# A change to a kernel

A Trainium2 kernel in raw Bass. Each change is traced through the code before it is run; then its result is given, and at the end why.

## The inputs

From the reference program:

~~~python
D_MODEL = 1024
BATCH = 1
SEQ = 256
DEPTH = 2
N_MIXERS = 2
POOL_WINDOWS = (2, 4, 8, 16)
N_POOL_GROUPS = len(POOL_WINDOWS)
POOL_GROUP_DIM = D_MODEL // N_POOL_GROUPS
HEAD_DIM = 64
N_HEADS = D_MODEL // HEAD_DIM
DIL_CONFIGS = ((128, 1), (512, 4), (2048, 16))
N_DIL_GROUPS = len(DIL_CONFIGS)
ATTN_WIDTH = N_HEADS * HEAD_DIM
QKV_WIDTH = N_DIL_GROUPS * 3 * ATTN_WIDTH
D_FF = 2816
MACARON_WEIGHT = 0.5
ALPHA = (2.0 * DEPTH) ** 0.25
BETA = (8.0 * DEPTH) ** -0.25
LN_EPS = 1e-5
MASK_VALUE = -1e30
CTX_LEN = 256
GRID_W = 64
EPS = 1e-6
N_MOD = 9
FNET_GROUPS = 4
FNET_GROUP_DIM = 128
FNET_DIM = FNET_GROUPS * FNET_GROUP_DIM
NA_HEADS = 8
NA_HEAD_DIM = 64
NA_DIM = NA_HEADS * NA_HEAD_DIM
NA_KH = 8
NA_KW = 16
AB_IN_DIM = FNET_DIM + 3 * NA_DIM
AB_OUT_DIM = FNET_DIM + NA_DIM
MLA_HEADS = 8
MLA_NOPE = 128
MLA_ROPE = 64
MLA_V = 128
MLA_Q_RANK = 384
MLA_KV_RANK = 128
MLA_IN_DIM = MLA_Q_RANK + MLA_KV_RANK + MLA_ROPE
ROPE_BASE = 10000.0
Q_BLOCK = 128
def setup_inputs(seed=0):
    out = dict(first_inputs(seed))
    for name, value in second_inputs(seed + 1).items():
        if name != "x":
            out[name + "_2"] = value
    return out
def setup_inputs(seed=0):
    import zlib
    import numpy as np
    out = dict(_drawn_inputs(seed))
    spreads = {}
    factors = {'norm_g_2': 8.0,
     'ab_rpb_2': 8.0,
     'mla_g_q_2': 8.0,
     'mla_g_kv_2': 24.094,
     'final_g_2': 7.884}
    for name, (base, spread) in spreads.items():
        noise = np.random.default_rng([zlib.crc32(name.encode()), seed]).standard_normal(out[name].shape)
        drawn = base * np.exp(spread * noise) if base else spread * noise
        out[name] = jnp.asarray(drawn.astype(out[name].dtype))
    for name, factor in factors.items():
        out[name] = (out[name] * factor).astype(out[name].dtype)
    return out
~~~

## The kernel

This version passes the check below. Parts that the changes do not touch are left out, as marked.

~~~python
from contextlib import ExitStack
import numpy as np
import concourse.bass as bass
from concourse import mybir
F32 = mybir.dt.float32
F32R = mybir.dt.float32r
ALU = mybir.AluOpType
ACT = mybir.ActivationFunctionType
AX_X = mybir.AxisListType.X
P = 128
S = 256
D = 1024
DC = D // P
F = 2816
FC = F // P
DEPTH = 2
ALPHA = (2.0 * DEPTH) ** 0.25
LN_EPS = 1e-5
# ... lines 19 to 29 left out
GRID_W = 64
GRID_H = S // GRID_W
RPB_H, RPB_W = 15, 31
UNIT = 2048
RAW_SLOTS = 4
# ... lines 35 to 40 stand in the diff
        return self
    activation = tensor_tensor = tensor_scalar = scalar_tensor_tensor = tensor_copy = op
# ... lines 43 to 47 left out
    def wait_ge(self, sem, n):
        if sem is not None and self.seen.get(sem.name, 0) < n:
            self.seen[sem.name] = n
            self.e.wait_ge(sem, n)
# ... lines 52 to 58 left out
    def mark(self, name, *events, by=1):
        self.count[name] = self.count.get(name, 0) + by
        for event in events:
            self.value[event] = (name, self.count[name])
        return self.sem.get(name), by
    def at(self, *event):
        if not self.wet:
            return None, 0
        name, n = self.value[event]
        return self.sem[name], n
class Attention:
    def __init__(self, k, tag, items, begin, keys, bufs, groups, alone=(7,)):
        self.tag, self.items, self.begin, self.keys, self.groups = tag, items, begin, keys, groups
# ... lines 72 to 76 left out
        at = (2 * i + j) % 8
        return self.k.m["soft"][:, what, at:at + 1]
    def diagonal(self, i, j):
        at = (2 * i + j) % 4
# ... lines 81 to 87 left out
        self.use = {}
# ... lines 89 to 108 left out
    def gain(self, name, i):
        c = self.col[name] + i
        return self.m["cols"][:, c:c + 1]
    def ps(self, *key):
        return self.m["banks"][self.use[key]]
    def tok(self):
        return self.m["tmp"][:, :].rearrange("p (s t d) -> p s t d", s=2, t=2)
    def tmp_chunks(self):
        return self.m["tmp"][:, :].rearrange("p (d t) -> p d t", d=DC)
# ... lines 118 to 150 left out
        tmp, work, lat, const = self.m["tmp"], self.m["work"], self.m["latent"], self.m["const"]
        hi, lo = (lat[:, i * 768:(i + 1) * 768].rearrange("p (c t) -> p c t", c=3) for i in range(2))
# ... lines 153 to 166 left out
class Pe:
    def __init__(self, k, e):
        self.k, self.m, self.q, self.mark, self.at = k, k.m, Line(e), k.marks.mark, k.marks.at
# ... lines 170 to 174 left out
        self.norming = None
    def bank(self, *key, alone=None):
        b = alone
        if b is None:
            b = self.ring.pop(0)
            self.ring.append(b)
        if not self.k.marks.wet:
            self.k.use[key] = b
        if b in self.user:
            self.q.wait_ge(*self.at("free", self.user[b]))
        self.user[b] = key
        return self.m["banks"][b]
    def take(self, src, parts=None):
# ... lines 188 to 198 left out
    def mm(self, out, lhs, rhs, start=True, stop=True, *events):
        done = self.q.e.matmul(out, lhs, rhs, start=start, stop=stop)
        if events:
            done.then_inc(*self.mark("product", *events))
# ... lines 203 to 206 left out
    def transpose(self, out, in_, *events):
        n = in_.shape[0]
        done = self.q.e.transpose(out, in_, self.m["ident"][0:n, 0:n])
        if events:
            done.then_inc(*self.mark("product", *events))
    def accumulate(self, hi, lo, out, n_k, x, events, order=None, midway=None):
        for i, c in enumerate(order or range(n_k)):
            if i == n_k // 2 and midway:
                midway()
            x_c = x(c)
            for j, o in enumerate(out):
                w = min(P, hi.shape[2] - j * P)
                self.mm3(o[0:w], (hi[:, c, j * P:j * P + w], lo[:, c, j * P:j * P + w]), x_c,
                         i == 0, i == n_k - 1, *(events[j] if i == n_k - 1 else ()))
    def inputs(self, epoch, t0, n):
        hi, lo = self.m["in_hi"], self.m["in_lo"]
        def chunk(c):
            for s in range(t0 // S, (t0 + n) // S):
# ... lines 225 to 231 stand in the diff
            unit, hi, lo = self.take(view[:, :, c0:c0 + width])
            keys = [(*tag, c0 // P + i) for i in range((width + P - 1) // P)]
# ... lines 234 to 246 stand in the diff
                        midway=self.advance)
        events = [[("full", keys[0])], [("full", keys[1]), ("used", unit)]]
        self.accumulate(hi, lo, [b[:, S:2 * S] for b in banks], DC, self.inputs(epoch, S, S), events)
    def advance(self):
# ... lines 251 to 254 left out
        self.norming = (name, step + 1) if step < 2 else None
    def mean(self, name, s, total):
        ps = self.bank("mean", name, s)
        self.q.wait_ge(*self.at("ones"))
        self.q.wait_ge(*self.at("total", name, s))
        self.mm(ps[:, 0:S], self.m["mean_w"][:, :], total, True, True, ("full", ("mean", name, s)))
# ... lines 261 to 264 left out
        layer, n, half = self.halves.pop(0)
# ... lines 266 to 291 left out
        ps = self.bank("cols")
# ... lines 293 to 295 left out
    def ffn(self, i, epoch, out_norm, both_norm=None):
# ... lines 297 to 302 left out
        for g, (first, last) in enumerate(self.k.groups(n)):
# ... lines 304 to 324 left out
            streams = n == 2 * S and last == FC
            for d0 in range(0, DC - 2 if streams else DC, 2):
                keys = [("down", i, g, d0), ("down", i, g, d0 + 1)]
                banks = [self.bank(*key) for key in keys]
                for f0, f1 in parts:
                    unit, hi, lo = self.take(down[:, f0:f1, d0 * P:d0 * P + 2 * P])
                    if i == 3 and d0 == 0 and f1 == last:
                        self.mean("ctx", 1, self.m["tmp"][:, S:2 * S])
                    for d in range(2):
                        events = ([("full", keys[d])] if f1 == last else []) + ([("used", unit)] if d else [])
                        for f in range(f0, f1):
                            self.q.wait_ge(*self.at("h", i, f))
                            self.mm3(banks[d][:, 0:n],
# ... lines 338 to 351 stand in the diff
        units = [self.take(down[:, f0:f1, (DC - 2) * P:]) for f0, f1 in parts]
        for s in BOTH:
            keys = [("down", i, g, DC - 2, s), ("down", i, g, DC - 1, s)]
            banks = [self.bank(*key) for key in keys]
            for (f0, f1), (unit, hi, lo) in zip(parts, units):
# ... lines 357 to 364 left out
                if s == 1 and f0 == first:
                    self.norming = (both_norm, 0)
                    self.advance()
        self.advance()
    def first_products(self, gate, up):
# ... lines 370 to 378 stand in the diff
        self.mean("lat", 0, self.m["tmp"][:, 0:S])
# ... lines 380 to 392 stand in the diff
        self.project(("pool_in",), a["pool_w_in"][0], D, self.inputs(epoch, 0, S), S, backwards=True)
        unit, hi, lo = self.take(a["pool_w_group"][0].rearrange("g (c p) e -> p (g c) e", p=P))
        for e in reversed(range(DC)):
# ... lines 396 to 398 left out
            for c in (2 * g, 2 * g + 1):
                events = [("full", ("pool_y", e))] + ([("used", unit)] if e == 0 else [])
                self.mm3(ps[:, 0:S], (hi[:, c, j:j + P], lo[:, c, j:j + P]), (h_hi[:, c, :], h_lo[:, c, :]),
                         c % 2 == 0, c % 2 == 1, *(events if c % 2 else ()))
# ... lines 403 to 410 stand in the diff
            if step < len(items):
                scores(items[step], self.bank("scores", tag, step), ("full", ("scores", tag, step)))
# ... lines 413 to 452 left out
        rows = self.m["tmp"][:, 0:2048].rearrange("p (t n) -> p t n", t=n_tiles)
# ... lines 454 to 458 left out
                               *([("full", ("rows", tag, c))] if t == n_tiles - 1 else ()))
    def value_rows(self, tag, w_dram, x, n_tiles):
        n_k, n = w_dram.shape[0] // P, w_dram.shape[1]
        view = w_dram.rearrange("(k p) n -> p k n", p=P)
        width = min(UNIT // n_k, 512, n)
        for c0 in range(0, n, width):
# ... lines 465 to 472 left out
                    events = [("full", ("v", *tag, c0, t))] + ([("used", unit)] if t == n_tiles - 1 else [])
                    self.mm(ps[:, 0:width], xl[:, tok], hi[:, c, :], False, c == n_k - 1,
                            *(events if c == n_k - 1 else ()))
    def dilated_mixer(self, epoch):
# ... lines 477 to 501 left out
        for hq in range(HEADS // 4):
            for g in range(DIL_GROUPS):
                for which in range(3):
                    c0 = (g * 3 + which) * D + hq * quad
                    if which < 2:
                        self.project(("qk", hq, g, which), w_qkv[:, c0:c0 + quad], quad, x, S)
                    else:
                        self.value_rows(("dil", hq, g), w_qkv[:, c0:c0 + quad], x, 2)
                    self.attend_slot(att, slot, scores, values)
                    slot += 1
# ... lines 512 to 519 stand in the diff
        x = self.inputs(epoch, 0, n)
        uT, qT, kT, v = self.k.na_buffers()
# ... lines 522 to 547 left out
        for place, (name, i, c0) in enumerate(self.k.na_units()):
# ... lines 549 to 607 left out
        unit, hi, lo = self.take(view[:, :, D - 2 * P:])
# ... lines 609 to 619 left out
        ps = self.bank("sum", name)
# ... lines 621 to 624 left out
    def mla_mixer(self, epoch):
# ... lines 626 to 637 left out
        ps = self.bank("kr")
        self.mm(ps[:, 0:n], b["dup"], b["kr"][0:ROPE, :], True, True, ("full", ("kr",)))
        ps = self.bank("kr_turned")
# ... lines 641 to 659 left out
        unit, hi, lo = self.take(a["mla_w_uk_2"][0].rearrange("(k p) n -> p k n", p=P))
# ... lines 661 to 677 left out
            h = item[1]
            return [b["v"][:, c, h * P:(h + 1) * P] for c in range(4)]
# ... lines 680 to 686 stand in the diff
            ps = self.bank("out", d)
            x = self.m["x"][:, d, 0:S]
            self.transpose(ps[:, 0:P], x[:, 0:P])
            self.transpose(ps[:, P:2 * P], x[:, P:2 * P], ("full", ("out", d)))
# ... lines 691 to 705 stand in the diff
        self.fourier_na_mixer("rA")
        self.ffn(5, "rB", None, "rC")
# ... lines 708 to 711 left out
class Act:
    def __init__(self, k, e):
        self.k, self.m, self.q, self.mark, self.at = k, k.m, Line(e), k.marks.mark, k.marks.at
        self.taken = self.split = self.place = 0
        self.norming = None
        self.tmp_free, self.stat_free, self.h_free, self.in_free = [], [], [], []
        self.chunk_free = {}
        self.x = {}
    def free(self, events):
        for event in events:
            self.q.wait_ge(*self.at(*event))
    def take(self, ahead=SPLIT_SLOTS):
# ... lines 724 to 737 left out
        name, layer, i, shift, step = self.norming
# ... lines 739 to 748 left out
        self.norming = (name, layer, i, shift, step + 1) if step < 2 else None
    def root(self, name, s, t0, n=S, silu_next=False):
        v, y = (self.m["stat"][:, i, t0:t0 + n] for i in range(2))
        self.q.wait_ge(*self.at("variance", name, s))
        self.q.e.activation(y, v, ACT.Ln).then_inc(*self.mark("log", ("log", name, s)))
        self.q.wait_ge(*self.at("log", name, s))
        self.q.e.activation(y, y, ACT.Exp, scale=-0.5).then_inc(*self.mark("root", ("rough_root", name, s)))
        if silu_next:
            self.q.e.preload_act_table_set("silu_and_others")
    def rms_chunks(self, name, layer, shift, s, chunks):
        tmp, tok = self.k.tmp_chunks(), slice(s * S, s * S + S)
        for d in chunks:
# ... lines 761 to 763 left out
            self.q.e.activation(self.m["in_hi"][:, d, tok], tmp[:, d, tok], ACT.Identity, bias=sh).then_inc(
                *self.mark("in_hi", ("in_hi", name, d, s)))
    def feed_norm(self, name, d, streams):
# ... lines 767 to 771 left out
        self.q.e.activation(self.k.tmp_chunks()[:, d, t0:t0 + n], self.m["x"][:, d, t0:t0 + n],
                            ACT.Square).then_inc(
            *self.mark("squared", *(("x_square", name, d, s) for s in streams)))
    def residual(self, events, norm, d, streams):
        for s, event in zip(streams, events):
# ... lines 777 to 782 stand in the diff
        for d in range(DC):
            self.x[s, d] = ("x", name, d)
            if s == 0:
                self.q.wait_ge(*self.at("x", name, d))
                self.q.e.activation(self.m["in_hi"][:, d, 0:S], self.m["x"][:, d, 0:S], ACT.Copy).then_inc(
                    *self.mark("in_hi", ("in_hi", name, d, 0)))
        self.tmp_free = self.tmp_free + [("full", ("ctx" if s else "x", DC - 1))]
    def columns(self):
        ps, cols = self.k.ps("cols"), self.m["cols"]
# ... lines 792 to 795 left out
        c0 = self.k.col["c_2"]
# ... lines 797 to 799 left out
        self.stat_free = [("full", ("cols",))]
    def ffn(self, i, out_norm, streams=(0,), both=None):
# ... lines 802 to 804 left out
        for g, (first, last) in enumerate(self.k.groups(n)):
            for f0 in range(first, last, 2):
# ... lines 807 to 819 left out
                for f in (f0, f0 + 1):
# ... lines 821 to 827 left out
                    self.q.e.activation(h_hi[:, f - first, :], h32, ACT.Copy).then_inc(
# ... lines 829 to 836 left out
            by_stream = n == 2 * S and last == FC
            for d0 in range(0, DC - 2 if by_stream else DC, 2):
                for f0, f1 in parts:
# ... lines 840 to 848 stand in the diff
                self.take(SPLIT_SLOTS - 1)
# ... lines 850 to 857 left out
        self.chunk_free = {}
# ... lines 859 to 867 left out
    def first_products(self):
        self.take(2)
        self.layer_norm("ln5", 5, split=False, meanwhile=lambda: self.take(1), feed="lat")
        self.root("lat", 0, 0, silu_next=True)
        self.rms_chunks("r40", 0, 0, 0, range(DC))
# ... lines 873 to 907 stand in the diff
            self.chunk_free = {}
    def project(self, n_out, evacuate, backwards=False):
        width = min(2 * P, n_out)
        for c0 in sorted(range(0, n_out, width), reverse=backwards):
            self.take(SPLIT_SLOTS)
            for j in range((width + P - 1) // P):
                evacuate(c0 // P + j)
    def pool_mixer(self):
# ... lines 916 to 918 left out
        def keep(d):
            self.q.wait_ge(*self.at("full", ("pool_in", d)))
            self.free(self.tmp_free)
            self.q.e.activation(padded[:, d, pad:pad + S], self.k.ps("pool_in", d)[:, 0:S], ACT.Copy).then_inc(
                *self.mark("pool_u", ("free", ("pool_in", d))))
            if d % 2:
                g = d // 2
                stat = self.m["stat"][:, g % 2, :].rearrange("p (d t) -> p d t", d=2)
                self.q.wait_ge(*self.at("mixed32", g))
                self.free(self.h_free)
                self.q.e.activation(h_hi[:, 2 * g:2 * g + 2, :], stat, ACT.Copy).then_inc(
                    *self.mark("mixed_hi", ("mixed_hi", g)))
        self.project(D, keep, backwards=True)
        self.in_free = [("full", ("pool_in", 1))]
        self.take()
        for e in reversed(range(DC)):
# ... lines 935 to 938 left out
            self.q.e.activation(t, self.k.ps("pool_y", e)[:, 0:S], ACT.Copy,
                                scale=self.k.gain("pool_scale", e)).then_inc(
                *self.mark("pool_y", ("free", ("pool_y", e))))
            self.q.wait_ge(*self.at("free", ("pool_y", e)))
# ... lines 943 to 949 stand in the diff
        buf, exps = self.k.attention_buffers()
        for step in range(len(items) + 3):
            if step < len(items):
                n = keys(items[step])
                p = exps[step % 3][:, 0:n]
                src = p if biased(items[step]) else self.k.ps("scores", tag, step)[:, 0:n]
                neg, total = (m["soft"][:, i, step % 4:step % 4 + 1] for i in (1, 2))
# ... lines 957 to 959 left out
                self.q.e.activation(p, src, ACT.Exp, bias=neg, scale=scale, accum_out=total).then_inc(
# ... lines 961 to 996 left out
            self.q.e.activation(self.m["in_hi"][:, chunk0 + c, 0:n], self.k.ps("rows", tag, c)[:, 0:n],
                                ACT.Copy).then_inc(*self.mark("in_hi", ("in_hi", name, chunk0 + c, 0)))
        self.tmp_free = [("full", ("rows", tag, n_chunks - 1))]
    def value_rows(self, tag, k_rows, n, n_tiles, dst):
        width = min(UNIT // (k_rows // P), 512, n)
        for c0 in range(0, n, width):
# ... lines 1003 to 1009 left out
    def dilated_mixer(self):
# ... lines 1011 to 1015 left out
            self.q.e.activation(self.m["in_hi"][:, chunk, tok], self.k.ps("attended", "dil", chunk)[:, 0:S],
                                ACT.Copy).then_inc(*self.mark("in_hi", ("in_hi", "dil_rows", chunk, 1)))
        slot = -9
        for hq in range(HEADS // 4):
            qT, kT, v = self.k.dilated_buffers(hq)
            for g in range(DIL_GROUPS):
                self.h_free = entry_free if hq < 2 else [("full", ("scores", "dil", 4 * hq - 5, 1))]
                for which, dst, factor in ((0, qT, HEAD ** -0.5), (1, kT, 1.0)):
                    def keep(c, key=("qk", hq, g, which), dst=dst, factor=factor, g=g):
                        self.q.wait_ge(*self.at("full", (*key, c)))
                        self.free(self.h_free)
                        self.q.e.activation(dst[:, g, c, :], self.k.ps(*key, c)[:, 0:S], ACT.Copy,
                                            scale=factor).then_inc(*self.mark("kept", ("free", (*key, c))))
# ... lines 1029 to 1037 left out
        self.tmp_free = self.h_free = [("values", "dil", 15)]
        def add(d):
# ... lines 1040 to 1043 left out
            self.free([self.x[0, d - 2]] if d > 1 else [])
            self.free(self.stat_free)
# ... lines 1046 to 1051 stand in the diff
    def fourier_na_mixer(self):
        n = 2 * S
# ... lines 1054 to 1056 left out
        def attended(c):
            self.free(self.in_free)
            self.q.e.activation(self.m["in_hi"][:, 4 + c, 0:n], self.k.ps("attended", "na", c)[:, 0:n],
                                ACT.Copy).then_inc(*self.mark("in_hi", ("in_hi", "na_rows", 4 + c, 0)))
# ... lines 1061 to 1091 left out
            self.q.e.activation(self.m["in_hi"][:, g, 0:n], self.k.ps("four", g)[:, 0:n], ACT.Copy).then_inc(
                *self.mark("in_hi", ("in_hi", "na_rows", g, 0)))
# ... lines 1094 to 1097 left out
        self.tmp_free = [("full", ("four", 3))]
# ... lines 1099 to 1117 left out
        squares = self.m["work"][:, 7680:12288]
        def keep(key, dst, ps, sem, event):
            self.q.wait_ge(*self.at("full", key))
            self.q.e.activation(dst, ps, ACT.Copy).then_inc(*self.mark(sem, ("free", key), event))
# ... lines 1122 to 1144 left out
        key = ("mla_kr", 0)
# ... lines 1146 to 1171 left out
        self.tmp_free = [("full", ("v", "mla", 512, 3)), ("latent_lo", "kv", 0)]
# ... lines 1173 to 1180 left out
        self.root(name, 0, 0, silu_next=True)
        self.rms_chunks(name, layer, shift, 0, range(DC))
        self.stat_free = self.tmp_free = [("in", name, DC - 1, 0)]
# ... lines 1184 to 1214 left out
class Dve:
    def __init__(self, k, e):
        self.k, self.m, self.q, self.mark, self.at = k, k.m, Line(e), k.marks.mark, k.marks.at
# ... lines 1218 to 1221 left out
        self.norming = None
        self.tmp_free, self.stat_free, self.h_free, self.in_free = [], [], [], []
        self.x = {}
    def free(self, events):
        for event in events:
            self.q.wait_ge(*self.at(*event))
    def take(self, ahead=SPLIT_SLOTS):
# ... lines 1229 to 1267 left out
        layer, n, half = self.halves.pop(0)
# ... lines 1269 to 1278 left out
        name, layer, i, shift, scale, step = self.norming
# ... lines 1280 to 1293 left out
        self.norming = (name, layer, i, shift, scale, step + 1) if step < 2 else None
# ... lines 1295 to 1299 left out
        self.q.e.scalar_tensor_tensor(self.m["gain"][:, :, :], self.m["mod"][:, layer, scale * DC:scale * DC + DC, :],
                                      1.0, norm_g, ALU.add, ALU.mult).then_inc(*self.mark("gain", ("gain", name)))
    def variance(self, name, s, key, factor, eps, t0, n=S):
        v = self.m["stat"][:, 0, t0:t0 + n]
        self.q.wait_ge(*self.at("full", key))
        self.free(self.stat_free)
        self.q.e.tensor_scalar(v, self.k.ps(*key)[:, 0:n], factor, eps, ALU.mult, ALU.add).then_inc(
            *self.mark("variance", ("variance", name, s), ("free", key)))
    def newton(self, name, s, t0, n=S):
# ... lines 1309 to 1315 left out
        self.q.e.scalar_tensor_tensor(y, t, 1.5, y, ALU.add, ALU.mult).then_inc(
            *self.mark("newton", ("root", name, s)))
    def rms_chunks(self, name, norm, layer, shift, s, chunks):
        tmp, tok = self.k.tmp_chunks(), slice(s * S, s * S + S)
        y = self.m["stat"][:, 1, tok]
        chunks = list(chunks)
        for i, d in enumerate(chunks):
            g = self.m["gain"][:, d, s:s + 1]
            self.q.wait_ge(*self.at("root", norm, s))
            self.q.wait_ge(*self.at("gain", norm))
            self.q.wait_ge(*self.at("full", ("mean", norm, s)))
            self.q.e.scalar_tensor_tensor(tmp[:, d, tok], self.m["x"][:, d, tok], g, y, ALU.mult, ALU.mult).then_inc(
# ... lines 1328 to 1331 left out
    def rms_low(self, name, layer, shift, s, d):
        o, hi, lo = (v[:, d, s * S:s * S + S] for v in (self.k.tmp_chunks(), self.m["in_hi"], self.m["in_lo"]))
        sh = self.m["mod"][:, layer, shift * DC + d, s:s + 1]
        self.q.wait_ge(*self.at("in_hi", name, d, s))
        self.free(self.in_free)
        self.q.e.scalar_tensor_tensor(lo, o, sh, hi.bitcast(F32), ALU.add, ALU.subtract).then_inc(
            *self.mark("in_lo", ("in", name, d, s)))
    def feed_norm(self, name, d, streams):
# ... lines 1340 to 1353 stand in the diff
        if d == 0:
            return
        total = tmp[:, 0, t0:t0 + n]
        for s in streams:
            self.q.wait_ge(*self.at("x_square", name, d, s))
            self.q.wait_ge(*self.at("sum", name, d - 1, s) if d > 1 else self.at("x_square", name, 0, s))
        events = [("sum", name, d, s) for s in streams]
        if d == DC - 1:
            events += [("total", name, s) for s in streams]
# ... lines 1363 to 1373 stand in the diff
        self.q.wait_ge(*self.at("mod", layer, 2 * slot + 1))
        for s in streams:
# ... lines 1376 to 1380 left out
            self.q.e.scalar_tensor_tensor(x, p, gate, x, ALU.mult, ALU.add).then_inc(*self.mark("x_added", *events))
# ... lines 1382 to 1384 left out
    def setup(self):
        m = self.m
        self.q.e.memset(m["ones"][:, :], 1.0).then_inc(*self.mark("filled"))
        self.q.e.memset(m["mean_w"][:, :], 1.0 / D).then_inc(*self.mark("filled", ("ones",)))
# ... lines 1389 to 1400 left out
        self.tmp_free = self.tmp_free + [("full", (key, DC - 1))]
    def first_low(self, d):
        x, hi, lo = (self.m[n][:, d, 0:S] for n in ("x", "in_hi", "in_lo"))
        self.q.wait_ge(*self.at("in_hi", "x0", d, 0))
        self.q.e.tensor_tensor(lo, x, hi.bitcast(F32), ALU.subtract).then_inc(*self.mark("in_lo", ("in", "x0", d, 0)))
    def ffn(self, i, out_norm, streams=(0,), gated=None, both=None):
# ... lines 1407 to 1409 left out
        for g, (first, last) in enumerate(self.k.groups(n)):
# ... lines 1411 to 1481 left out
    def first_products(self):
# ... lines 1483 to 1485 left out
        self.variance("lat", 0, ("mean", "lat", 0), 1.0, RMS_EPS, 0)
        self.newton("lat", 0, 0)
        self.rms_chunks("r40", "lat", 0, 0, 0, range(DC))
# ... lines 1489 to 1540 stand in the diff
            self.take()
            for j in range((width + P - 1) // P):
                if evacuate:
                    evacuate(c0 // P + j)
# ... lines 1545 to 1584 left out
        self.project(D, window, backwards=True)
        self.in_free = [("full", ("pool_in", 1))]
        self.tmp_free = [("mixed32", 0)]
# ... lines 1588 to 1590 left out
            self.q.e.tensor_tensor(h_lo[:, DC + e, :], self.m["stat"][:, 2 + e % 2, 0:S],
                                   h_hi[:, DC + e, :].bitcast(F32), ALU.subtract).then_inc(
                *self.mark("pool_lo", ("pool_lo", e)))
# ... lines 1594 to 1941 left out
def build_program(nc, a, out):
    with ExitStack() as ctx:
        place = [nc.sbuf_base + (-nc.sbuf_base) % 64]
        def at(name, shape, dtype, offset):
            return nc.alloc_sbuf_tensor_at(name, shape, dtype, offset=offset)
# ... lines 1947 to 1986 left out
        k.marks.begin(lambda name: ctx.enter_context(nc.semaphore(name)))
# ... lines 1988 to 2046 left out
def build(nc, shapes):
# ... lines 2048 to 2050 left out
    a["scratch"] = nc.dram_tensor("rpb_rows", (NA_HEADS * RPB_H, GRID_W, P), F32, kind="Internal").ap()
# ... lines 2052 to 2068 left out
~~~

## The check

Each version is built for the chip and then run in the instruction-level simulator with its race detector on. The run must end, and the outputs must be finite and agree with the reference within bounds. A version can fail by a data race, a semaphore race, a deadlock, NaN or inf, wrong values, a read of memory that it has not written, or a refusal by the build. The simulator fills memory that was never written with NaN and refuses most reads of bytes that still belong to an earlier tile. The race detector takes semaphore waits and drains, with what follows from them, as order. Queue order serves between TensorE's matmuls and transposes, except in the row-tile case below; on another engine it does not order a compute instruction's write after an earlier compute instruction's read, whatever the distance. It also counts as data races, when nothing orders them, two engines on one PSUM bank and 32-partition quadrant, reads included; two matmuls from different row tiles of one tiling mode into one bank and quadrant; and two Pool instructions in which different Q7 cores both read or both write the same 16 partitions, the cores being counted from each operand's start partition. A wait on an engine's compute instruction covers its earlier compute instructions. Most reads of SBUF or PSUM bytes last written under another tensor's name are refused, padding included.

## Change 1, to the kernel above

~~~diff
--- before.py
+++ after.py
@@ -35,6 +35,7 @@
 SPLIT_SLOTS = 3
 H_CHUNKS = 24
 FAR = 1e32
+PILOT = DC // 2
 BOTH = (0, 1)
 class Dry:
     def op(self, *args, **kwargs):
@@ -225,7 +226,7 @@
                 self.q.wait_ge(*self.at("in", epoch, c, s))
             return hi[:, c, t0:t0 + n], lo[:, c, t0:t0 + n]
         return chunk
-    def project(self, tag, w_dram, n_out, x, n, backwards=False, order=None, epoch=None):
+    def project(self, tag, w_dram, n_out, x, n, backwards=False, order=None, epoch=None, pilot=None):
         view = w_dram.rearrange("(k p) n -> p k n", p=P)
         width = min(2 * P, n_out)
         for c0 in sorted(range(0, n_out, width), reverse=backwards):
@@ -234,13 +235,14 @@
             if self.norming and n == 2 * S:
                 self.start_product(unit, hi, lo, epoch, keys)
             else:
-                self.product(unit, hi, lo, hi.shape[1], x, n, keys, order)
-    def product(self, unit, hi, lo, n_k, x, n, keys, order=None):
+                self.product(unit, hi, lo, hi.shape[1], x, n, keys, order,
+                             (lambda: self.pilot(pilot)) if pilot and c0 == PILOT * P else None)
+    def product(self, unit, hi, lo, n_k, x, n, keys, order=None, midway=None):
         banks = [self.bank(*key) for key in keys]
         events = [[("full", key)] for key in keys]
         events[-1].append(("used", unit))
         self.accumulate(hi, lo, [b[:, 0:n] for b in banks], n_k, x, events, order,
-                        self.advance if self.norming else None)
+                        self.advance if self.norming else midway)
     def start_product(self, unit, hi, lo, epoch, keys):
         banks = [self.bank(*key) for key in keys]
         self.accumulate(hi, lo, [b[:, 0:S] for b in banks], DC, self.inputs(epoch, 0, S), [(), ()],
@@ -338,14 +340,15 @@
                                      (hi[:, f - f0, d * P:d * P + P], lo[:, f - f0, d * P:d * P + P]),
                                      (h_hi[:, f - first, :], h_lo[:, f - first, :]),
                                      f == first, f == last - 1, *(events if f == f1 - 1 else ()))
-                    if f1 == last and d0 == DC - 2 and out_norm:
-                        self.mean(out_norm, 0, self.mean_total(out_norm))
+                    if out_norm and out_norm[0:2] == "ln":
+                        if f0 == first and d0 == PILOT:
+                            self.pilot(out_norm)
+                    elif f1 == last and d0 == DC - 2 and out_norm:
+                        self.mean(out_norm, 0, self.m["tmp"][:, 0:S])
                     if d0 < DC - 2:
                         self.tick()
             if streams:
                 self.down_by_stream(i, g, first, last, down, both_norm)
-    def mean_total(self, name):
-        return self.k.tmp_chunks()[:, 0, S:2 * S] if name[0:2] == "ln" else self.m["tmp"][:, 0:S]
     def down_by_stream(self, i, g, first, last, down, both_norm):
         h_hi, h_lo = self.k.h_views(2 * S)
         parts = [(first, last - 7), (last - 7, last)]
@@ -370,9 +373,9 @@
         context, latents = self.inputs("r40", S, S), self.inputs("r40", 0, S)
         units = [self.take(gate[:, :, 0:2 * P])]
         banks = [[self.bank("gate", 4, 0), self.bank("gate", 4, 1)]]
-        self.accumulate(*units[0][1:], [b[:, S:2 * S] for b in banks[0]], DC, context, [(), ()])
+        self.accumulate(*units[0][1:], [b[:, S:2 * S] for b in banks[0]], DC, context, [(), ()],
+                        midway=lambda: self.moments("ln5"))
         self.point("mixer", 4)
-        self.variance("ln5")
         units.append(self.take(up[:, :, 0:2 * P]))
         banks.append([self.bank("up", 4, 0), self.bank("up", 4, 1)])
         self.accumulate(*units[1][1:], [b[:, S:2 * S] for b in banks[1]], DC, context, [(), ()])
@@ -380,13 +383,28 @@
         for name, (unit, hi, lo), taken in zip(("gate", "up"), units, banks):
             events = [[("full", (name, 4, 0))], [("full", (name, 4, 1)), ("used", unit)]]
             self.accumulate(hi, lo, [b[:, 0:S] for b in taken], DC, latents, events)
-    def variance(self, name):
-        square = self.k.tmp_chunks()[:, :, S:2 * S]
-        ps = self.bank("var", name)
-        for d in range(DC):
-            self.q.wait_ge(*self.at("square", name, d // 2))
-            self.mm(ps[:, 0:S], self.m["mean_w"][:, :], square[:, d, :], d == 0, d == DC - 1,
-                    *([("full", ("var", name))] if d == DC - 1 else ()))
+    def pilot(self, name):
+        ps = self.bank("pilot", name)
+        self.q.wait_ge(*self.at("ones"))
+        self.q.wait_ge(*self.at("total", name, 0))
+        self.mm(ps[:, 0:S], self.m["mean_w"][:, :], self.k.tmp_chunks()[:, 0, S:2 * S], True, True,
+                ("full", ("pilot", name)))
+    def moments(self, name):
+        first, second = self.bank("first", name), self.bank("second", name)
+        chunks, w = self.k.tmp_chunks(), self.m["mean_w"][:, :]
+        self.q.wait_ge(*self.at("c_pair", name))
+        self.mm(first[:, 0:S], w, self.m["stat"][:, 2, 0:S], True, False)
+        self.q.wait_ge(*self.at("square_part", name))
+        self.mm(second[:, 0:S], w, chunks[:, 0, S:2 * S], True, False)
+        self.mm(second[:, 0:S], w, chunks[:, 1, S:2 * S], False, False)
+        for d in (DC - 2, DC - 1):
+            self.q.wait_ge(*self.at("c", name, d))
+            self.mm(first[:, 0:S], w, chunks[:, d, 0:S], False, d == DC - 1,
+                    *([("full", ("first", name))] if d == DC - 1 else ()))
+        for d in (DC - 2, DC - 1):
+            self.q.wait_ge(*self.at("square", name, d))
+            self.mm(second[:, 0:S], w, chunks[:, d, S:2 * S], False, d == DC - 1,
+                    *([("full", ("second", name))] if d == DC - 1 else ()))
     def pool_mixer(self, epoch):
         a = self.k.a
         h_hi, h_lo = self.k.h_views(S)
@@ -403,8 +421,7 @@
         def y(c):
             self.q.wait_ge(*self.at("pool_lo", c))
             return h_hi[:, DC + c, :], h_lo[:, DC + c, :]
-        self.project(("pool_out",), a["pool_w_out"][0], D, y, S, order=range(DC)[::-1])
-        self.mean("ln1", 0, self.mean_total("ln1"))
+        self.project(("pool_out",), a["pool_w_out"][0], D, y, S, order=range(DC)[::-1], pilot="ln1")
     def attend(self, tag, items, scores, parts, width, values):
         buf, exps = self.k.attention_buffers()
         for step in range(len(items) + 3):
@@ -512,8 +529,8 @@
         for slot in range(slot, att.slots):
             self.attend_slot(att, slot, scores, values)
         self.ring.append(7)
-        self.project(("dil_out",), self.k.a["attn_w_out"][0], D, self.inputs("dil_rows", S, S), S)
-        self.mean("ln4", 0, self.mean_total("ln4"))
+        self.project(("dil_out",), self.k.a["attn_w_out"][0], D, self.inputs("dil_rows", S, S), S,
+                     pilot="ln4")
     def fourier_na_mixer(self, epoch):
         m, w_in = self.m, self.k.a["ab_w_in_2"][0]
         n = 2 * S
@@ -680,7 +697,7 @@
         self.attend("mla", self.k.mla_items(), scores, lambda item: 4, P, values)
         self.turn_rows("mla", 2, DC, ("mla", 15))
         self.project(("mla_out",), a["mla_w_o_2"][0], D, self.inputs("mla_rows", 0, S), S)
-        self.mean("rE", 0, self.mean_total("rE"))
+        self.mean("rE", 0, self.m["tmp"][:, 0:S])
     def finish(self):
         for d in range(DC):
             self.q.wait_ge(*self.at("scaled", d))
@@ -691,15 +708,15 @@
     def program(self):
         self.setup()
         self.ffn(0, "x0", "ln0")
-        self.variance("ln0")
+        self.moments("ln0")
         self.pool_mixer("ln0")
-        self.variance("ln1")
+        self.moments("ln1")
         self.ffn(1, "ln1", "ln2")
-        self.variance("ln2")
+        self.moments("ln2")
         self.ffn(2, "ln2", "ln3")
-        self.variance("ln3")
+        self.moments("ln3")
         self.dilated_mixer("ln3")
-        self.variance("ln4")
+        self.moments("ln4")
         self.ffn(3, "ln4", "ln5")
         self.period = 2
         self.ffn(4, "r40", None, "rA")
@@ -777,6 +794,18 @@
             self.x[s, d] = event
         if norm:
             self.feed_norm(norm, d, streams)
+    def feed_layer_norm(self, name, d):
+        chunks = self.k.tmp_chunks()
+        self.free(self.tmp_free)
+        if d == PILOT:
+            for r in range(0, PILOT, 2):
+                self.q.wait_ge(*self.at("c", name, r + 1))
+                self.q.e.activation(chunks[:, r:r + 2, S:2 * S], chunks[:, r:r + 2, 0:S], ACT.Square).then_inc(
+                    *self.mark("squared", ("square", name, r + 1)))
+        if d >= PILOT:
+            self.q.wait_ge(*self.at("c", name, d))
+            self.q.e.activation(chunks[:, d, S:2 * S], chunks[:, d, 0:S], ACT.Square).then_inc(
+                *self.mark("squared", ("square", name, d)))
     def setup(self):
         self.transpose_in("x0", 0)
     def transpose_in(self, name, s):
@@ -840,9 +869,12 @@
                     self.take()
                     if i == 3 and d0 == 0:
                         self.context_norm(parts.index((f0, f1)))
+                layer = out_norm[0:2] == "ln"
                 for d in (d0, d0 + 1):
                     self.residual([("x", i, g, d, s) for s in streams],
-                                  out_norm if last == FC and out_norm[0:2] != "ln" else None, d, streams)
+                                  out_norm if last == FC and not layer else None, d, streams)
+                    if layer:
+                        self.feed_layer_norm(out_norm, d)
             self.h_free = [("full", ("down", i, g, DC - 1))]
             if by_stream:
                 self.take()
@@ -873,35 +905,39 @@
         self.stat_free = self.tmp_free = [("in", "r40", DC - 1, 0)]
         self.split_to(self.taken + 2)
     def layer_norm(self, name, index, permuted=False, split=True, meanwhile=None, feed=None):
-        tmp = self.k.tmp_chunks()
-        centred, square = tmp[:, :, 0:S], tmp[:, :, S:2 * S]
-        for r0 in range(0, DC, 2):
-            self.q.wait_ge(*self.at("centred", name, r0 // 2))
-            self.q.e.activation(square[:, r0:r0 + 2, :], centred[:, r0:r0 + 2, :], ACT.Square).then_inc(
-                *self.mark("squared", ("square", name, r0 // 2)))
+        chunks = self.k.tmp_chunks()
+        key = ("first", name)
+        self.q.wait_ge(*self.at("full", key))
+        self.q.e.activation(self.m["stat"][:, 2, 0:S], self.k.ps(*key)[:, 0:S], ACT.Square).then_inc(
+            *self.mark("squared", ("mean_square", name)))
         if meanwhile:
             meanwhile()
         self.root(name, 0, 0, silu_next=split and index % 3 != 0)
+        def keep(d):
+            self.q.wait_ge(*self.at("normed", name, d))
+            self.q.e.activation(self.m["x"][:, d, 0:S], chunks[:, d, 0:S], ACT.Identity,
+                                bias=self.k.gain("ln_bias", index * DC + d)).then_inc(
+                *self.mark("x_act", ("x", name, d)))
         for d in range(DC):
-            gain, bias = self.k.gain("ln_gain", index * DC + d), self.k.gain("ln_bias", index * DC + d)
-            c, hi = centred[:, d, :], self.m["in_hi"][:, d, 0:S]
-            c_ = c
-            if permuted:
-                c_, hi = c.rearrange("p (c b a) -> p c b a", a=4, b=4), hi.rearrange("p (a b c) -> p c b a", a=4, b=4)
-            self.q.wait_ge(*self.at("normed", name, d))
+            self.x[0, d] = ("x", name, d)
             if split:
+                hi, q = self.m["in_hi"][:, d, 0:S], chunks[:, d, 0:S]
+                if permuted:
+                    q, hi = q.rearrange("p (c b a) -> p c b a", a=4, b=4), hi.rearrange("p (a b c) -> p c b a", a=4, b=4)
+                self.q.wait_ge(*self.at("normed", name, d))
                 self.free(self.in_free)
-                self.q.e.activation(hi, c_, ACT.Identity, scale=gain, bias=bias).then_inc(
+                self.q.e.activation(hi, q, ACT.Identity, bias=self.k.gain("ln_bias", index * DC + d)).then_inc(
                     *self.mark("in_hi", ("in_hi", name, d, 0)))
-            if d % 2:
-                self.q.e.activation(self.m["x"][:, d, 0:S], c, ACT.Identity, scale=gain, bias=bias).then_inc(
-                    *self.mark("x_act", ("x", name, d)))
-            self.x[0, d] = ("x", name, d)
-            self.chunk_free[d] = [("x", name, d)] + ([("in_hi", name, d, 0)] if split else [])
+            if d % 2 and (permuted or not split):
+                keep(d)
+            self.chunk_free[d] = [("x", name, d)]
             if feed and d > 1:
                 self.feed_norm(feed, d - 2, (0,))
+        if split and not permuted:
+            for d in range(DC):
+                keep(d)
         self.stat_free = [("normed", name, DC - 1)]
-        self.tmp_free = self.chunk_free[DC - 1] + self.stat_free
+        self.tmp_free = [("x", name, DC - 1)] + ([("in", name, DC - 1, 0)] if split else self.stat_free)
         if feed:
             self.feed_norm(feed, DC - 2, (0,))
             self.feed_norm(feed, DC - 1, (0,))
@@ -943,7 +979,7 @@
             self.q.e.activation(h_hi[:, DC + e, :], t, ACT.Copy).then_inc(*self.mark("pool_hi", ("pool_hi", e)))
         self.stat_free = [("pool_lo", 0)]
         self.tmp_free = [("mixed32", 0)]
-        self.project(D, lambda d: self.residual([("x", "pool", d)], None, d, (0,)))
+        self.project(D, lambda d: self.feed_layer_norm("ln1", d))
         self.h_free = [("full", ("pool_out", DC - 1))]
     def attend(self, tag, items, keys, biased, scale):
         m = self.m
@@ -1046,6 +1082,7 @@
             self.q.e.activation(t.rearrange("p (c b a) -> p c b a", a=4, b=4), natural, ACT.Copy).then_inc(
                 *self.mark("kept", ("free", key)))
             self.residual([("x", "dil", d)], None, d, (0,))
+            self.feed_layer_norm("ln4", d)
         self.project(D, add)
         self.in_free = [("full", ("dil_out", DC - 1))]
         self.stat_free = [("x", "dil", DC - 1)]
@@ -1340,14 +1377,14 @@
         t0, n = streams[0] * S, S * len(streams)
         tmp = self.k.tmp_chunks()
         if name[0:2] == "ln":
-            if d == 0:
+            if d == 0 or d >= PILOT:
                 return
             total = tmp[:, 0, S:2 * S]
             self.q.wait_ge(*self.at(*self.x[0, d]))
             self.free(self.tmp_free)
             self.q.wait_ge(*self.at("sum", name, d - 1, 0) if d > 1 else self.at(*self.x[0, 0]))
             first = self.m["x"][:, 0, 0:S] if d == 1 else total
-            events = [("sum", name, d, 0)] + ([("total", name, 0)] if d == DC - 1 else [])
+            events = [("sum", name, d, 0)] + ([("total", name, 0)] if d == PILOT - 1 else [])
             self.q.e.tensor_tensor(total, first, self.m["x"][:, d, 0:S], ALU.add).then_inc(
                 *self.mark("summed", *events))
             return
@@ -1363,11 +1400,52 @@
         self.q.e.tensor_tensor(total, total, tmp[:, d, t0:t0 + n], ALU.add).then_inc(*self.mark("summed", *events))
     def add_scaled(self, event, key, d, src, norm):
         x = self.m["x"][:, d, 0:S]
+        if d == PILOT:
+            self.pilot(norm)
+        if d >= PILOT:
+            c = self.k.tmp_chunks()[:, d, 0:S]
+            self.q.wait_ge(*self.at("ahead", norm, d))
+            self.q.e.tensor_tensor(c, c, src, ALU.add).then_inc(
+                *self.mark("x_added", event, ("c", norm, d), *([("free", key)] if key else ())))
+            self.x[0, d] = event
+            if d == PILOT + 1:
+                self.moment_parts(norm)
+            return
         self.q.wait_ge(*self.at(*self.x[0, d]))
         self.q.e.scalar_tensor_tensor(x, x, ALPHA, src, ALU.mult, ALU.add).then_inc(
             *self.mark("x_added", event, *([("free", key)] if key else ())))
         self.x[0, d] = event
         self.feed_norm(norm, d, (0,))
+    def pilot(self, name):
+        x, chunks, key = self.m["x"][:, :, 0:S], self.k.tmp_chunks(), ("pilot", name)
+        minus = self.m["stat"][:, 3, 0:S]
+        self.q.wait_ge(*self.at("full", key))
+        self.free(self.stat_free)
+        self.q.e.tensor_scalar(minus, self.k.ps(*key)[:, 0:S], -float(DC // PILOT), None, ALU.mult).then_inc(
+            *self.mark("pilot", ("minus", name), ("free", key)))
+        self.q.wait_ge(*self.at("minus", name))
+        self.free(self.tmp_free)
+        for d in range(PILOT, DC):
+            self.q.wait_ge(*self.at(*self.x[0, d]))
+            self.q.e.scalar_tensor_tensor(chunks[:, d, 0:S], x[:, d, :], ALPHA, minus, ALU.mult, ALU.add).then_inc(
+                *self.mark("pilot", ("ahead", name, d)))
+        both = minus[:, None, :].broadcast_to([P, 2, S])
+        for r in range(0, PILOT, 2):
+            self.q.e.tensor_tensor(chunks[:, r:r + 2, 0:S], x[:, r:r + 2, :], both, ALU.add).then_inc(
+                *self.mark("pilot", ("c", name, r), ("c", name, r + 1)))
+    def moment_parts(self, name):
+        chunks = self.k.tmp_chunks()
+        self.q.wait_ge(*self.at("c", name, PILOT + 1))
+        self.q.e.tensor_tensor(self.m["stat"][:, 2, 0:S], chunks[:, PILOT, 0:S], chunks[:, PILOT + 1, 0:S],
+                               ALU.add).then_inc(*self.mark("moment_part", ("c_pair", name)))
+        total = chunks[:, 0:2, S:2 * S]
+        self.q.wait_ge(*self.at("square", name, PILOT - 1))
+        self.q.e.tensor_tensor(total, total, chunks[:, 2:4, S:2 * S], ALU.add).then_inc(
+            *self.mark("moment_part", ("squares", name)))
+        self.q.wait_ge(*self.at("squares", name))
+        self.q.wait_ge(*self.at("square", name, PILOT + 1))
+        self.q.e.tensor_tensor(total, total, chunks[:, 4:6, S:2 * S], ALU.add).then_inc(
+            *self.mark("moment_part", ("square_part", name)))
     def add_gated(self, layer, slot, event, key, d, streams, norm):
         ps = self.k.ps(*key)
         self.q.wait_ge(*self.at("full", key))
@@ -1489,52 +1567,67 @@
         self.stat_free = self.tmp_free = []
         self.split_to(self.taken + 2)
     def layer_norm(self, name, index, permuted=False, split=True, meanwhile=None, feed=None):
-        x = self.m["x"][:, :, 0:S]
-        centred = self.k.tmp_chunks()[:, :, 0:S]
-        key = ("mean", name, 0)
-        mean = self.k.ps(*key)[:, 0:S][:, None, :].broadcast_to([P, 2, S])
-        self.q.wait_ge(*self.at("full", key))
-        self.free(self.tmp_free)
-        for r0 in range(0, DC, 2):
-            events = [("centred", name, r0 // 2)] + ([("free", key)] if r0 == DC - 2 else [])
-            self.q.e.tensor_tensor(centred[:, r0:r0 + 2, :], x[:, r0:r0 + 2, :], mean, ALU.subtract).then_inc(
-                *self.mark("centred", *events))
+        chunks, x = self.k.tmp_chunks(), self.m["x"][:, :, 0:S]
+        first, second = ("first", name), ("second", name)
+        mean = self.k.ps(*first)[:, 0:S][:, None, :].broadcast_to([P, 2, S])
+        def centre(r):
+            c = chunks[:, r:r + 2, 0:S]
+            events = [("centred", name, r)] + ([("free", first)] if r == DC - 2 else [])
+            self.q.wait_ge(*self.at("full", first))
+            self.q.wait_ge(*self.at("c", name, r + 1))
+            self.q.wait_ge(*self.at("square", name, r + 1))
+            self.q.e.tensor_tensor(c, c, mean, ALU.subtract).then_inc(*self.mark("centred", *events))
+        centre(0)
+        v = self.m["stat"][:, 0, 0:S]
+        self.q.wait_ge(*self.at("full", second))
+        self.q.wait_ge(*self.at("mean_square", name))
+        self.q.e.scalar_tensor_tensor(v, self.k.ps(*second)[:, 0:S], LN_EPS, self.m["stat"][:, 2, 0:S], ALU.add,
+                                      ALU.subtract).then_inc(*self.mark("variance", ("variance", name, 0),
+                                                                        ("free", second)))
+        centre(2)
+        centre(4)
         if meanwhile:
             meanwhile()
-        self.variance(name, 0, ("var", name), 1.0, LN_EPS, 0)
         self.newton(name, 0, 0)
         y = self.m["stat"][:, 1, 0:S]
+        self.q.wait_ge(*self.at("root", name, 0))
         for d in range(DC):
             gain, bias = self.k.gain("ln_gain", index * DC + d), self.k.gain("ln_bias", index * DC + d)
-            c = centred[:, d, :]
-            self.q.wait_ge(*self.at("root", name, 0))
-            self.q.e.tensor_tensor(c, c, y, ALU.mult).then_inc(*self.mark("normed", ("normed", name, d)))
-            if d % 2 == 0:
+            c = chunks[:, d, 0:S]
+            if d == 2:
+                centre(6)
+            self.q.wait_ge(*self.at("centred", name, d - d % 2))
+            self.q.e.scalar_tensor_tensor(c, c, gain, y, ALU.mult, ALU.mult).then_inc(
+                *self.mark("normed", ("normed", name, d)))
+            self.x[0, d] = ("x", name, d)
+            if d % 2 == 0 and (permuted or not split):
                 self.q.wait_ge(*self.at("normed", name, d))
-                self.q.e.tensor_scalar(x[:, d, :], c, gain, bias, ALU.mult, ALU.add).then_inc(
+                self.q.e.tensor_scalar(x[:, d, :], c, bias, None, ALU.add).then_inc(
                     *self.mark("x_dve", ("x", name, d)))
-            self.x[0, d] = ("x", name, d)
             if split and d:
-                self.layer_low(name, d - 1, permuted)
+                self.layer_low(name, d - 1, index, permuted)
             if feed and d > 1:
                 self.feed_norm(feed, d - 2, (0,))
         self.stat_free = []
         self.tmp_free = [("x", name, DC - 1)]
         if split:
-            self.layer_low(name, DC - 1, permuted)
-            self.tmp_free.append(("in_hi", name, DC - 1, 0))
+            self.layer_low(name, DC - 1, index, permuted)
         if feed:
             self.feed_norm(feed, DC - 2, (0,))
             self.feed_norm(feed, DC - 1, (0,))
-    def layer_low(self, name, d, permuted):
-        o, hi, lo = (self.m[n][:, d, 0:S] for n in ("x", "in_hi", "in_lo"))
-        if permuted:
-            o = o.rearrange("p (c b a) -> p c b a", a=4, b=4)
-            hi, lo = (v.rearrange("p (a b c) -> p c b a", a=4, b=4) for v in (hi, lo))
-        self.q.wait_ge(*self.at("x", name, d))
+    def layer_low(self, name, d, index, permuted):
+        q, hi, lo = self.k.tmp_chunks()[:, d, 0:S], *(self.m[n][:, d, 0:S] for n in ("in_hi", "in_lo"))
         self.q.wait_ge(*self.at("in_hi", name, d, 0))
         self.free(self.in_free)
-        self.q.e.tensor_tensor(lo, o, hi.bitcast(F32), ALU.subtract).then_inc(*self.mark("in_lo", ("in", name, d, 0)))
+        if permuted:
+            x = self.m["x"][:, d, 0:S].rearrange("p (c b a) -> p c b a", a=4, b=4)
+            hi, lo = (v.rearrange("p (a b c) -> p c b a", a=4, b=4) for v in (hi, lo))
+            self.q.wait_ge(*self.at("x", name, d))
+            self.q.e.tensor_tensor(lo, x, hi.bitcast(F32), ALU.subtract).then_inc(
+                *self.mark("in_lo", ("in", name, d, 0)))
+            return
+        self.q.e.scalar_tensor_tensor(lo, q, self.k.gain("ln_bias", index * DC + d), hi.bitcast(F32), ALU.add,
+                                      ALU.subtract).then_inc(*self.mark("in_lo", ("in", name, d, 0)))
     def project(self, n_out, evacuate, backwards=False):
         width = min(2 * P, n_out)
         for c0 in sorted(range(0, n_out, width), reverse=backwards):
~~~

### Trace

1. Hunks in order.
- `PILOT = DC // 2` is 4.
- `Pe.project`/`product` gain a `pilot` name and a `midway` callback.
- `Pe.ffn` issues `self.pilot` at `f0 == first and d0 == PILOT`; `mean_total` goes.
- `first_products` calls `moments("ln5")` midway through the first context product.
- `Pe.variance` is replaced by `pilot` (one bank) and `moments` (banks "first" and "second").
- `program` calls `moments`.
- Act gains `feed_layer_norm`, which writes squares to `tmp[:, d, S:2S]`, and a Square of the "first" bank into `stat[2]`.
- Act `layer_norm` adds bias only; `keep` writes x.
- Dve `feed_norm` stops at chunk 3. `add_scaled` branches at 4, and `pilot` and `moment_parts` are new.
- Dve `layer_norm` centres from the "first" bank, and takes the variance from "second" minus `stat[2]`.
- `layer_low` reads tmp and the bias.

2. Arithmetic of the pilot. `feed_norm` sums x chunks 0 to 3; `total` fires at d=3. `mean_w` holds 1/1024, so the bank holds sum/1024. The factor `-float(DC // PILOT)` is -2, giving minus the mean over 512 features. For d in 4..7, "ahead" is ALPHA*x + minus, and `add_scaled` then adds src. For d in 0..3, x already holds the sum and `both` is added. All eight chunks of c are the new x shifted by one value per token.

3. Does "first" omit chunks 0 to 3? The matmuls take `stat[2]` (c4+c5), c6 and c7. Chunks 0 to 3 were shifted by their own mean, so their total is zero up to rounding. "second" takes tmp chunks 0 and 1 after `moment_parts` adds squares 2,3 and 4,5 to them, then squares 6 and 7. The variance is E(c²)+eps-mean². The formula holds.

4. Can the pilot deadlock? In the pool output, c0 runs 0, 256, 512, 768. At c0=512 the banks for 4 and 5 are taken and `midway` fires at i=4. Pe waits `total`, which needs the adds of d=0..3, all from earlier products. Dve at d=4 waits `full pilot` before it waits on "ahead", and Pe has issued the pilot before finishing product 4. Act at d=4 waits ("c", name, 1) and ("c", name, 3), which Dve marks inside `pilot`. In the ffn, Pe issues the pilot after the first part of d0=4. No printed cycle appears.

5. Does a square overwrite the running total too soon? The total sits in chunk 0, columns S:2S. Act's first square writes chunks 0 and 1 there after ("c", name, 1). That event follows Dve's wait on `full pilot`, so the pilot matmul has read the total. Closed by `self.q.wait_ge(*self.at("full", key))` in `Dve.pilot`.

6. Writers of `stat[2]`. Dve writes c4+c5 with event `c_pair`, and Pe waits for it. Act overwrites it with the mean square after ("full", "first"), which comes at d=7, after Pe's read of `stat[2]`. Dve reads it after `mean_square`. These accesses are chained.

7. Does centring damage c while others read it? `centre(r)` waits for `full first`, which covers Pe's reads of c6 and c7, and for ("square", name, r+1), which covers Act's reads. The `c_pair` add is Dve's own read of c4 and c5. Its completion is implied by `full first`, because Pe waited on `c_pair`. That also holds.

8. Who reads the "first" bank, and when? Act runs:
`self.q.wait_ge(*self.at("full", key))`
`self.q.e.activation(self.m["stat"][:, 2, 0:S], self.k.ps(*key)[:, 0:S], ACT.Square)`
with key ("first", name). Dve runs `centre(0)` first of all, whose operands are c and `mean = self.k.ps(*first)[:, 0:S]...broadcast_to([P, 2, S])`. Both accesses cover 128 partitions of one PSUM bank, so all four quadrants.

9. Is there an order between those two reads? The waits of `centre(0)` are `full first`, ("c", name, 1) and ("square", name, 1). The last is an Act event, but it is Act's square of chunks 0 and 1, issued at d=4 and so before the squares of 4 to 7 and before the mean square. A wait on it says nothing of the later Square. In the other direction, Act waits only for `full first`. It has no wait on ("centred", name, 0).
The first Dve wait on ("mean_square", name) stands after `centre(0)`. It orders `centre(2)`, `centre(4)` and `centre(6)` behind Act's read, but not `centre(0)`. Both engines are released by the same matmul semaphore, so the accesses may well run together.

10. Does reading alone count? The Trainium skill's PSUM page says any two engines on one bank and quadrant collide, ScalarE reads with VectorE reads included, with wrong data and an error. The check also counts reads. In the old code the mean and var banks were both read by Dve only, through `centred` and `variance`; Act squared the SBUF copy. The overlap is therefore new. It occurs first for ln0, in the first call of `layer_norm`, and again for each ln norm.

11. Other places briefly. The "second" bank is read by Dve only after `full second`. The "pilot" bank is read by Dve alone. The "first" bank is freed by `centre(6)`, after the variance waited for `mean_square`, so its reuse is ordered against Act. Each new VectorE instruction with PSUM has one PSUM tensor operand, and outputs go to SBUF. `keep` for unpermuted norms reads tmp after `normed`. Dve's next `tmp_free` is ("x", name, 7), which covers Act's reads. `layer_low` runs on Dve after `in_hi`, and Act's new `tmp_free` includes ("in", name, 7, 0).

12. Weighing. The arithmetic, slot reuse and progress hold on the printed lines. The unordered pair of step 9 does not depend on omitted code: the lines before both accesses are printed, and none connects them. It should be met at ln0, ahead of any output comparison. The forecast is a data race: a PSUM bank conflict between Act's Square of the "first" bank and Dve's `centre(0)`.

Verdict before the run: it fails with a data race (chance of passing: 4 in 100).

### Result

The version failed with a data race.

~~~text
PsumBankConflict: PSUM bank conflict (core 0): DVE READ(bank1) and the earlier Activation READ(bank1) both use PSUM bank 1, partitions 0-31, and nothing orders them: the earlier instruction is Activation instruction #100 and engine DVE is only synchronized with Activation instructions through #97.
Prior Instruction I-1250 : ACT Activation wait:S[product]>=82 out=[dt.float32@stat_70_set+1024:[[2048, 128], [1, 256]]] in=[dt.float32@bank1_set:[[512, 128], [1, 256]], 0, 1, 0] func=ActivationFunctionType.Square  update:S[squared]++1
Current Instruction I-4591 : DVE TensorTensor wait:S[pilot]>=6 out=[dt.float32@tmp_65_set:[[4096, 128], [512, 2], [1, 256]]] in=[dt.float32@tmp_65_set:[[4096, 128], [512, 2], [1, 256]], dt.float32@bank1_set:[[512, 128], [0, 2], [1, 256]]] op=AluOpType.subtract  update:S[centred]++1
~~~

## Trying a fix

Steps 8 and 9 found it: Activation #100, the Square reading "first" (bank 1), meets `centre(0)`, the subtract waiting `S[pilot]>=6`, while DVE has synchronized only through #97. The repair here puts `centre(0)` behind `mean_square`; the existing wait only needs to move up.

~~~diff
--- before.py
+++ after.py
@@ -1578,8 +1578,8 @@
             self.q.wait_ge(*self.at("square", name, r + 1))
             self.q.e.tensor_tensor(c, c, mean, ALU.subtract).then_inc(*self.mark("centred", *events))
+        self.q.wait_ge(*self.at("mean_square", name))
         centre(0)
         v = self.m["stat"][:, 0, 0:S]
         self.q.wait_ge(*self.at("full", second))
-        self.q.wait_ge(*self.at("mean_square", name))
         self.q.e.scalar_tensor_tensor(v, self.k.ps(*second)[:, 0:S], LN_EPS, self.m["stat"][:, 2, 0:S], ALU.add,
                                       ALU.subtract).then_inc(*self.mark("variance", ("variance", name, 0),
~~~

Act's only read of "first" now completes before any VectorE read of that bank, in every ln norm. No cycle is added: the Square waits for the matmuls, not for `centre(0)`, and VectorE already waited for it before the variance. No buffer or semaphore is added. The remaining risk is a second fault hidden behind ln0, likely in reuse of `stat` or `tmp` on left-out lines, as in `newton` or the dilated output. Chance of passing: 77 in 100.

The patched version passed the check.

The run confirms that the moved wait closes the conflict and that the second fault the forecast feared in `stat` or `tmp` does not show in the simulator; the patched version was not run on a chip. The patch cures the fault with a real order and gives up the overlap of Act's Square with `centre(0)`. The opposite order, Act waiting for ("centred", name, 0) before its Square, was another place to mend.

## Why change 1 failed

One completion event that releases two engines orders neither against the other, and the check counts reads of one PSUM bank and quadrant as accesses. Before the change, VectorE alone read the banks of the layer norms, so no such order was needed. By the Trainium skill's PSUM page, colliding ScalarE and VectorE reads mostly get wrong data on trn2, and an error is raised, so a chip run whose reads overlap would be harmed (not run).

The trace in hindsight. The forecast was right, and steps 8 and 9 decided it. Step 12's claim that the fault does not depend on omitted code is borne out. Step 1 says that `layer_low` reads tmp and the bias, which is true of its unpermuted branch only; the permuted branch still reads x, and the fault does not turn on it. The patched version, in which one wait stands earlier, passes; in the simulator this settles the doubts about deadlock, `stat` row 2, buffer reuse and arithmetic that steps 2 to 7 and 11 closed.

To carry over. When a change lets a second engine access a PSUM bank and 32-partition quadrant that another engine also accesses, reads included, check that something orders the two accesses, as a wait does here; waiting on the same matmul event does not order the two engines against each other.
